# A change to a kernel

A Trainium2 kernel in raw Bass. Each change is traced through the code before it is run; then its result is given, and at the end why.

## The inputs

From the reference program:

~~~python
D_MODEL = 1024
BATCH = 1
SEQ = 256
DEPTH = 2
HEAD_DIM = 64
S5_WIDTH = D_MODEL // 4
S5_GROUP = 16
S5_GROUPS = S5_WIDTH // S5_GROUP
S5_STATE = 64
MOBA_WIDTH = 3 * D_MODEL // 8
MOBA_HEADS = MOBA_WIDTH // HEAD_DIM
GDN_WIDTH = 3 * D_MODEL // 8
GDN_HEADS = GDN_WIDTH // HEAD_DIM
MIX_WIDTH = S5_WIDTH + MOBA_WIDTH + GDN_WIDTH
IN_SIZES = (S5_WIDTH, MOBA_WIDTH, MOBA_WIDTH, MOBA_WIDTH,
            GDN_WIDTH, GDN_WIDTH, GDN_WIDTH, GDN_WIDTH, GDN_HEADS, GDN_HEADS)
IN_COLS = sum(IN_SIZES)
MOBA_BLOCK = 256
MOBA_TOPK = 3
MOBA_QBLOCK = 32
GDN_CHUNK = 64
CONV_WIDTH = 4
D_FF = 7 * D_MODEL // 2
N_EXPERTS = 8
TOP_K = 2
N_DENSE = (DEPTH + 1) // 2
N_MOE = DEPTH // 2
DEEPNORM_ALPHA = (2 * DEPTH) ** 0.25
DEEPNORM_BETA = (8 * DEPTH) ** -0.25
LN_EPS = 1e-5
RMS_EPS = 1e-6
kernel_name = "hymba_s5_moba_gdn_deepnorm_moe"
F32 = jnp.float32
~~~

The reference program's inputs, by name, type and shape:

~~~text
x: float32 [1, 256, 1024]
w_in: float32 [2, 1024, 2956]
w_out: float32 [2, 1024, 1024]
s5_lam_re: float32 [2, 16, 64]
s5_lam_im: float32 [2, 16, 64]
s5_log_dt: float32 [2, 16]
s5_b_re: float32 [2, 16, 64, 16]
s5_b_im: float32 [2, 16, 64, 16]
s5_c_re: float32 [2, 16, 16, 64]
s5_c_im: float32 [2, 16, 16, 64]
s5_d: float32 [2, 16, 16]
s5_glu_w: float32 [2, 256, 256]
s5_glu_b: float32 [2, 256]
gdn_conv_w: float32 [2, 4, 1152]
gdn_a_log: float32 [2, 6]
gdn_dt_bias: float32 [2, 6]
gdn_norm_w: float32 [2, 64]
ln1_g: float32 [2, 1024]
ln1_b: float32 [2, 1024]
ln2_g: float32 [2, 1024]
ln2_b: float32 [2, 1024]
ffn_w_gate: float32 [1, 1024, 3584]
ffn_w_up: float32 [1, 1024, 3584]
ffn_w_down: float32 [1, 3584, 1024]
moe_router: float32 [1, 1024, 8]
moe_w_gate: float32 [1, 8, 1024, 3584]
moe_w_up: float32 [1, 8, 1024, 3584]
moe_w_down: float32 [1, 8, 3584, 1024]
~~~

## The kernel

This version passes the check below. Parts that the changes do not touch are left out, as marked.

~~~python
from contextlib import ExitStack
import numpy as np
import concourse.bass as bass
from concourse import mybir
ALU = mybir.AluOpType
ACT = mybir.ActivationFunctionType
F32 = mybir.dt.float32
F32R = mybir.dt.float32r
I32 = mybir.dt.int32
U32 = mybir.dt.uint32
AX_X = mybir.AxisListType.X
P = 128
D = 1024
T = 256
# ... lines 15 to 19 left out
NH = 6
CH = 64
NC = T // CH
ST = 8
# ... lines 24 to 34 left out
WIN = [(0, 512), (512, 512), (1024, 384), (1408, 512), (1920, 512), (2432, 524)]
# ... lines 36 to 44 left out
AT = {key: r for r, key in enumerate(SEQ)}
# ... lines 46 to 53 left out
CO = {n: 128 * i for i, n in enumerate(_names)} | {n: 128 * len(_names) + 64 * i for i, n in enumerate(_halves)}
# ... lines 55 to 57 left out
def constant_table():
    r = np.arange(P)
    a, b = r[:, None], r[None, :]
    same = (a // CH) == (b // CH)
    c = np.zeros((P, CW), np.float32)
    def put(name, v):
        n = CH if name in _halves else P
# ... lines 65 to 69 left out
    put("ch0", a < CH)
    put("ch1", a >= CH)
    put("ones", 1.0)
    put("causal", np.where(b <= a, 0.0, NEG))
    pos, col = a % CH, r[None, :CH]
# ... lines 75 to 85 left out
PO, PW = {}, 0
for _n, _w in (("lre", L * ST), ("lim", L * ST), ("ldt", L * ST), ("d", L * 2), ("gb", L * 2), ("conv", L * 36),
               ("alog", L * NH), ("dtb", L * NH), ("nw", L * HD), ("c", L * ST * 32), ("router", KT * NE)):
    PO[_n] = PW
# ... lines 90 to 93 left out
A_PHASE = A_ZF + 9248
# ... lines 95 to 98 left out
A_LO = A_HI + PARTS * PIECE
A_HT = A_LO + PARTS * PIECE
A_SG = A_HT + 4096
A_H = A_SG + 1024
# ... lines 103 to 115 stand in the diff
        def sb(name, cols, dt=F32):
            return ctx.enter_context(nc.sbuf_tensor(name, [P, cols], dt))
        sems = {}
        def sem(name):
            sems[name] = ctx.enter_context(nc.semaphore(name))
            return sems[name]
        arena = sb("arena", ARENA)
# ... lines 123 to 128 left out
        par = sb("par", PW)
        score_rows = sb("score_rows", NH * 3 * P)
        lnrow = score_rows[:, 0:2 * D].rearrange("p (g d) -> p g d", g=2)
        phase = arena[:, A_PHASE:A_PHASE + 2 * ST * T]
# ... lines 133 to 137 left out
        ps = ctx.enter_context(nc.psum_tensor("ps", [P, 8, 512], F32))
        def C(name, rows=slice(0, P)):
            return cst[rows, CO[name]:CO[name] + (CH if name in _halves else P)]
# ... lines 141 to 143 left out
        def zs(o, n):
            return arena[:, A_ZS + o:A_ZS + o + n]
        def zf(o, n):
            return arena[:, A_ZF + o:A_ZF + o + n]
        cos_t = phase[:, 0:ST * T].rearrange("p (j t) -> p j t", j=ST)
        sin_t = phase[:, ST * T:2 * ST * T].rearrange("p (j t) -> p j t", j=ST)
        b_mat = zs(O_BP, 512).rearrange("p (t r s) -> p t r s", t=2, r=2)
        c_mat = zs(O_CP, 512).rearrange("p (j r f) -> p j r f", j=ST, r=2)
        mt = [zs(O_M + 1024 * i, 1024) for i in range(4)]
        turns = zs(O_M, 4096).rearrange("p (r k j t) -> p r k j t", r=2, k=2, j=4)
        states = [zs(O_S + 2048 * r, 2048).rearrange("p (j t) -> p j t", j=ST) for r in range(2)]
        uT = zf(O_UT, 512).rearrange("p (f t) -> p f t", f=2)
        gw = zf(O_GW, 512).rearrange("p (k n) -> p k n", k=2)
        ys = zs(O_Y, 512).rearrange("p (f t) -> p f t", f=2)
        sig = zs(O_SIG, 512).rearrange("p (f t) -> p f t", f=2)
# ... lines 159 to 165 stand in the diff
        sq = zs(O_SQ, 1536).rearrange("p (c t) -> p c t", c=6)
        rn = zs(O_RN, 1536).rearrange("p (c t) -> p c t", c=6)
        def by_pair(o):
            return zs(o, 12 * CH).rearrange("p (i c) -> p i c", i=12)
        def kk_col(i):
            return P * (i % 4 if i < 6 else i % 2 if i < 8 else i - 8)
# ... lines 172 to 178 stand in the diff
        kd = zf(O_KD, 768).rearrange("p (b n) -> p b n", b=2)
        up = zf(O_UP, 768).rearrange("p (b n) -> p b n", b=2)
        wT = zf(O_WT, 768).rearrange("p (j t) -> p j t", j=3)
        w_by_chunk = zf(O_WT, 768).rearrange("p (g c s) -> p c g s", g=6, c=2)
        vp = zf(O_VP, 768).rearrange("p (b n) -> p b n", b=2)
        o = zf(O_O, 768).rearrange("p (b n) -> p b n", b=2)
        S = zf(O_ST, 384).rearrange("p (j e) -> p j e", j=3)
# ... lines 186 to 203 left out
        eg, ekl, eS, rsum, rinv = sm(120, 12), sm(132, 12), sm(144, 24), sm(180, 12), sm(192, 12)
# ... lines 205 to 222 left out
        proj_psum, proj_evac = sem("proj_psum"), sem("proj_evac")
        s5_step, s5_reduced, s5_sines = sem("s5_step"), sem("s5_reduced"), sem("s5_sines")
        phase_ready, c_ready = sem("phase_ready"), sem("c_ready")
        s5_params = sem("s5_params")
        bu_psum, bu_used, states_ready = sem("bu_psum"), sem("bu_used"), sem("states_ready")
        y_psum, y_sum, y_gelu, glu_psum, glu_sig = (sem(n) for n in ("y_psum", "y_sum", "y_gelu", "glu_psum",
                                                                      "glu_sig"))
        glu_bias = sem("glu_bias")
        sc_psum, sc_evac, sc_max, sc_exp, sc_norm = (sem(n) for n in ("sc_psum", "sc_evac", "sc_max", "sc_exp",
                                                                       "sc_norm"))
# ... lines 233 to 235 left out
        turned_back, turned, conv_v, z_silu = sem("turned_back"), sem("turned"), sem("conv_v"), sem("z_silu")
# ... lines 237 to 243 left out
        kv_psum, kv_evac = sem("kv_psum"), sem("kv_evac")
# ... lines 245 to 248 left out
        s_zero, ws_psum, qs_psum, vp_ready, su_psum, s_ready, qs_used = (
            sem(n) for n in ("s_zero", "ws_psum", "qs_psum", "vp_ready", "su_psum", "s_ready", "qs_used"))
# ... lines 251 to 265 left out
        dve_step, act_step, pool_step = sem("dve_step"), sem("act_step"), sem("pool_step")
# ... lines 267 to 273 left out
        class Order:
# ... lines 275 to 279 left out
            def wait(self):
                if self.n:
                    self.eng.wait_ge(self.s, self.n)
            def then(self, ins):
                self(ins)
                self.wait()
        def in_chunk(l, c):
            c0, n = WIN[c]
# ... lines 288 to 306 left out
        def _(sp):
# ... lines 308 to 346 left out
            def tokens_of(i, turned=None):
                rows = xg_rows[bass.ds(i * P, P), :] if not isinstance(i, int) else xg_rows[i * P:(i + 1) * P, :]
                if turned is not None:
                    sp.wait_ge(xg_psum, turned)
# ... lines 351 to 394 left out
        def phase_table(eng, step, l):
# ... lines 396 to 399 left out
            step.wait()
            cur, nxt = (pr, pi), (qr, qi)
            k = 1
            tmp = score_rows[:, 0:2048] if l else zs(O_M, 2048)
            while k < T:
                a = tmp[:, 0:ST * k].rearrange("p (j t) -> p j t", j=ST)
                b = tmp[:, 1024:1024 + ST * k].rearrange("p (j t) -> p j t", j=ST)
                cb = cur[0].unsqueeze(2).to_broadcast([P, ST, k])
                sb_ = cur[1].unsqueeze(2).to_broadcast([P, ST, k])
                step(tt(a, cos_t[:, :, 0:k], cb, ALU.mult))
                step(tt(b, sin_t[:, :, 0:k], sb_, ALU.mult))
                step.wait()
                step(tt(cos_t[:, :, k:2 * k], a, b, ALU.subtract))
                step.wait()
                step(tt(a, cos_t[:, :, 0:k], sb_, ALU.mult))
                step(tt(b, sin_t[:, :, 0:k], cb, ALU.mult))
                if 2 * k < T:
# ... lines 417 to 419 left out
                    step.wait()
                    step(tt(nxt[0], t0, t1, ALU.subtract))
                    step(eng.tensor_scalar(nxt[1], nxt[1], 2.0, None, ALU.mult))
                step.wait()
                last = tt(sin_t[:, :, k:2 * k], a, b, ALU.add)
                if 2 * k < T:
                    step(last)
                    step.wait()
# ... lines 428 to 430 left out
        def turn_forward(eng, step, t):
            tt = eng.tensor_tensor
            cs = cos_t[:, 4 * t:4 * t + 4, :].rearrange("p j t -> p (j t)")
            sn = sin_t[:, 4 * t:4 * t + 4, :].rearrange("p j t -> p (j t)")
            out_s = [states[r][:, 4 * t:4 * t + 4, :].rearrange("p j t -> p (j t)") for r in range(2)]
            step(tt(mt[0], mt[1], cs, ALU.mult))
            step.then(tt(mt[2], mt[3], sn, ALU.mult))
            step.then(tt(out_s[0], mt[0], mt[2], ALU.subtract))
            step(tt(mt[0], mt[3], cs, ALU.mult))
            step.then(tt(mt[2], mt[1], sn, ALU.mult))
            return tt(out_s[1], mt[0], mt[2], ALU.add)
        @block.gpsimd
        def _(pool):
            step = Order(pool, pool_step)
            pool.dma_start(cst[:, C_REV:CW], consts[:, C_REV:CW]).then_inc(tail_loaded, 16)
            pool.dma_start(par[:, :], params).then_inc(par_loaded, 16)
            pool.wait_ge(slot_loaded[0], 16)
            pool.dma_start(cst[:, P:C_REV], consts[:, P:C_REV]).then_inc(cst_loaded, 16)
            pool.dma_start(b_mat, s5_b[0]).then_inc(b_loaded, 16)
            pool.dma_start(gw, glu_w[0]).then_inc(glu_loaded, 16)
            for l in range(L):
                if l:
# ... lines 453 to 459 stand in the diff
                for c in range(6, 9):
                    pool.wait_ge(proj_evac, 13 * l + (13 if c == 8 else 10))
                    for w in range(4):
                        cb = cw[:, c, w:w + 1].to_broadcast([P, T])
                        if w == 0:
                            step.then(pool.tensor_tensor(qkv[:, c, :], cin[:, c, 0:T], cb, ALU.mult))
                            continue
                        step.then(pool.tensor_tensor(ctmp, cin[:, c, w:w + T], cb, ALU.mult))
                        ins = pool.tensor_tensor(qkv[:, c, :], qkv[:, c, :], ctmp, ALU.add)
                        if (c, w) == (8, 3):
# ... lines 470 to 475 stand in the diff
                    pool.wait_ge(la_ready, 3 * l + g + 1)
                    ij = slice(4 * g, 4 * g + 4)
                    ins = pool.tensor_tensor(M[1][:, ij, :], LA[:, ij, 1, :],
                                             C("lv1").unsqueeze(1).to_broadcast([P, 4, CH]), ALU.mult)
# ... lines 480 to 482 left out
                for v in range(2, 6):
# ... lines 484 to 488 left out
                    pool.tensor_tensor(M[v % 2], LA[:, :, 1, :],
                                       C(f"lv{v}").unsqueeze(1).to_broadcast([P, 12, CH]), ALU.mult)\
# ... lines 491 to 513 left out
        def _(act):
# ... lines 515 to 540 left out
            def expert(i, entries, r0, more):
                def turned(j):
# ... lines 543 to 574 left out
            for l in range(L):
# ... lines 576 to 579 left out
                if l == 0:
                    act.wait_ge(par_loaded, 16)
                    af(s5s[:, 0:16], par[:, PO["ldt"]:PO["ldt"] + 16], ACT.Exp).then_inc(s5_step, 1)
                    af(nA, par[:, PO["alog"]:PO["alog"] + 12], ACT.Exp).then_inc(nA_exp, 1)
# ... lines 584 to 588 left out
                def evac(n, *pairs):
                    act.wait_ge(proj_psum, 13 * l + n + 1)
                    for k, (dst, src) in enumerate(pairs):
                        ins = af(dst, src, ACT.Copy)
                        if k == len(pairs) - 1:
                            ins.then_inc(proj_evac, 1)
# ... lines 595 to 598 left out
                evac(0, (uT, ps[:, 4, :]))
# ... lines 600 to 607 left out
                for h in range(NH):
                    for b, (c0, n) in enumerate(((0, P), (P, T))):
                        af(sc[:, h, c0:c0 + n], sc[:, h, c0:c0 + n], ACT.Exp, bias=nmax[:, 6 * b + h:6 * b + h + 1],
                           accum_out=rsum[:, 6 * b + h:6 * b + h + 1]).then_inc(sc_exp, 1)
# ... lines 612 to 619 left out
                for q, bank in enumerate((3, 6, 7)):
# ... lines 621 to 631 left out
                step.wait()
# ... lines 633 to 640 left out
                af(ekl, ekl, ACT.Exp).then_inc(gs_exp, 1)
                for q, bank in enumerate((0, 4)):
                    act.wait_ge(gb_psum, 2 * l + q + 1)
                    af(dt_[:, 6 * q:6 * q + 6, :], ps[:, bank, 0:384].rearrange("p (i c) -> p i c", i=6), ACT.Exp)\
# ... lines 645 to 650 stand in the diff
                act.wait_ge(proj_evac, 13 * (l + 1))
                af(zt, zt, ACT.Silu).then_inc(z_silu, 1)
                for n in range(15):
                    act.wait_ge(a_psum, 15 * l + n + 1)
# ... lines 655 to 659 left out
                    if n == 5:
                        for q, bank in enumerate((0, 4, 7)):
                            act.wait_ge(kv_psum, 3 * l + q + 1)
                            af(zf(O_KV + 512 * q, 512), ps[:, bank, :], ACT.Copy).then_inc(kv_evac, 1)
# ... lines 664 to 667 left out
                act.wait_ge(y_sum, l + 1)
                af(ys, ys, ACT.Gelu_apprx_tanh).then_inc(y_gelu, 1)
# ... lines 670 to 719 left out
        def _(dve):
            v_ = nc.vector
            tt, ts, stt = v_.tensor_tensor, v_.tensor_scalar, v_.scalar_tensor_tensor
# ... lines 723 to 725 left out
            def s5_parameters():
# ... lines 727 to 744 left out
                stt(ahalf, half, -1.0, half, ALU.mult, ALU.max).then_inc(s5_reduced, 1)
# ... lines 746 to 765 left out
                step.then(tt(den, t1, t2, ALU.add))
                step.then(v_.reciprocal(den, den))
                step(tt(t1, xr, lre, ALU.mult))
                step.then(tt(t2, xi, lim, ALU.mult))
                step.then(tt(t1, t1, t2, ALU.add))
# ... lines 771 to 776 left out
                ts(gbh[:, :], par[:, PO["gb"]:PO["gb"] + 4], 0.5, None, ALU.mult).then_inc(glu_bias, 1)
                dve.wait_ge(nA_exp, 1)
                step.then(ts(nA, nA, -1.0, None, ALU.mult))
            def c_padded(l):
                cc = par[:, PO["c"] + 256 * l:PO["c"] + 256 * (l + 1)].rearrange("p (j r f) -> p j r f", j=ST, r=2)
                fr, fi = (s5s[:, 16 * k + 8 * l:16 * k + 8 * l + 8].unsqueeze(2).to_broadcast([P, ST, 16])
                          for k in (18, 19))
                t = [mt[0][:, 128 * k:128 * (k + 1)].rearrange("p (j f) -> p j f", j=ST) for k in range(4)]
                step(v_.memset(c_mat, 0.0))
# ... lines 786 to 789 left out
                for half in range(2):
                    rows, own = slice(64 * half, 64 * half + 64), slice(16 * half, 16 * half + 16)
                    step(tt(c_mat[rows, :, 0, own], t[0][rows], t[1][rows], ALU.subtract))
                    ins = stt(c_mat[rows, :, 1, own], t[2][rows], -1.0, t[3][rows], ALU.mult, ALU.subtract)
                    if half == 0:
                        step(ins)
                ins.then_inc(c_ready, 1)
                dve.wait_ge(c_ready, l + 1)
                step.wait()
            def convolve(l, first):
                cw = par[:, PO["conv"] + 36 * l:PO["conv"] + 36 * (l + 1)].rearrange("p (c w) -> p c w", c=9)
                dve.wait_ge(proj_evac, 13 * l + 7 + first // 2)
                for c in (first, first + 1):
                    step.then(ts(qkv[:, c, :], cin[:, c, 0:T], cw[:, c, 0:1], None, ALU.mult))
                    for w in range(1, 4):
                        ins = stt(qkv[:, c, :], cin[:, c, w:w + T], cw[:, c, w:w + 1], qkv[:, c, :],
                                  ALU.mult, ALU.add)
                        if w == 3 and c % 3 == 2:
                            ins.then_inc(conv_done, 1)
                        else:
                            step.then(ins)
            def s5_rotate(l, t):
                if t:
                    dve.wait_ge(turned, l + 1)
                dve.wait_ge(bu_psum, 2 * l + t + 1)
                for a, bank in enumerate(((6, 0), (6, 2))[t]):
                    two = slice(4 * t + 2 * a, 4 * t + 2 * a + 2)
                    bu = ps[:, bank:bank + 2, :].rearrange("p j (r t) -> p j r t", r=2)
                    for k, table in enumerate((cos_t, sin_t)):
                        turned_by = turns[:, :, k, 2 * a:2 * a + 2, :].rearrange("p r j t -> p j r t")
                        ins = tt(turned_by, bu, table[:, two, :].unsqueeze(2).to_broadcast([P, 2, 2, T]), ALU.mult)
# ... lines 821 to 825 left out
                step.wait()
                step(tt(mt[0], mt[0], mt[3], ALU.add))
                step.then(tt(mt[2], mt[2], mt[1], ALU.subtract))
            def s5_recur(l, t):
                for jj in range(4):
                    r0 = 16 * 20 + 8 * l + 4 * t + jj
                    rad = s5s[:, r0:r0 + 1].to_broadcast([P, T])
# ... lines 833 to 846 stand in the diff
                    for c in range(2):
                        xc = x[:, b, 512 * c:512 * (c + 1)]
                        if banks is not None:
                            sum_of(2 * b + c)
                            step.then(stt(xc, xc, ALPHA, ps[:, banks[2 * b + c], :], ALU.mult, ALU.add))
                        step(v_.bn_stats(stats[:, 6 * c:6 * c + 6], xc))
                    if b and between is not None:
                        between()
                    step.wait()
                    if b:
                        dve.wait_ge(ln_std, NB * n + b)
                    v_.bn_aggr(mvar, stats).then_inc(ln_var, 1)
                    dve.wait_ge(ln_var, NB * n + b + 1)
                    step.then(stt(x[:, b, :], x[:, b, :], mvar[:, 0:1], lnrow[:, 0, :], ALU.subtract, ALU.mult))
                    dve.wait_ge(ln_std, NB * n + b + 1)
                    step.then(v_.reciprocal(rstd, std[:, b:b + 1]))
                    s_done = out_ready if n == 3 else x_ready
                    stt(x[:, b, :], x[:, b, :], rstd, lnrow[:, 1, :], ALU.mult, ALU.add).then_inc(s_done, 1)
                    dve.wait_ge(s_done, (0 if n == 3 else NB * n) + b + 1)
            def x_transposed(n, banks):
                for q in range(2, 4):
                    dve.wait_ge(xt_psum, 4 * n + q + 1)
                    v_.tensor_copy(xT[:, 2 * q:2 * q + 2, :], ps[:, banks[q], :]).then_inc(xt_dve, 1)
# ... lines 870 to 894 left out
            def expert(i, entries, r0, more):
                def turned(j):
# ... lines 897 to 899 left out
                for r, (w, j, p) in enumerate(entries, r0):
# ... lines 901 to 909 left out
                    if (w, p) == ("D", 0) and (more or j < FC - 1):
                        turned(j + 1)
                if entries is OPENING:
                    turned(0)
# ... lines 914 to 918 left out
            for l in range(L):
                x_transposed(2 * l, (0, 1, 6, 7))
                if l == 0:
                    dve.wait_ge(par_loaded, 16)
                    s5_parameters()
                    phase_table(v_, step, 0)
# ... lines 925 to 929 left out
                step(v_.memset(cin[:, :, 0:3], 0.0))
                s5_rotate(l, 0)
                s5_recur(l, 0)
                convolve(l, 0)
                for h in range(NH):
                    bank = (2, 3, 0, 1, 4, 5)[h]
                    dve.wait_ge(sc_psum, NH * l + h + 1)
                    step(stt(sc[:, h, 0:P], ps[:, bank, 0:P], SCALE, C("causal"), ALU.mult, ALU.add))
                    step(ts(sc[:, h, P:2 * P], ps[:, bank, P:2 * P], SCALE, None, ALU.mult))
                    stt(sc[:, h, 2 * P:3 * P], ps[:, bank, 2 * P:3 * P], SCALE, C("causal"), ALU.mult, ALU.add)\
                        .then_inc(sc_evac, 1)
                dve.wait_ge(sc_evac, NH * (l + 1))
                step.wait()
                step(v_.tensor_reduce(nmax[:, 0:6], sc[:, :, 0:P], AX_X, ALU.max))
# ... lines 944 to 951 stand in the diff
                tt(qkv[:, 3:6, :], qkv[:, 3:6, :], rn[:, 3:6, :], ALU.mult).then_inc(qk_ready, 1)
                dve.wait_ge(proj_evac, 13 * l + 12)
                x3 = xx.rearrange("p (b h) -> p b h", b=2)
# ... lines 955 to 966 stand in the diff
                step.then(tt(x3, x3, na, ALU.mult))
                v_.tensor_copy(by_bh(g_i), xx.rearrange("p (b j r) -> p b j r", b=2, j=3)).then_inc(g_ready, 1)
                dve.wait_ge(g_ready, l + 1)
                tt(tg, C("cumc").unsqueeze(1).to_broadcast([P, 12, CH]), g_i.unsqueeze(2).to_broadcast([P, 12, CH]),
                   ALU.mult).then_inc(tg_ready, 1)
# ... lines 972 to 985 stand in the diff
                dve.wait_ge(dt_exp, 2 * (l + 1))
                step.then(tt(dt_, dt_, beta.unsqueeze(2).to_broadcast([P, 12, CH]), ALU.mult))
                for g, filled in enumerate((2, 3, 3)):
                    dve.wait_ge(kk_psum, 3 * l + filled)
                    ij = slice(4 * g, 4 * g + 4)
                    for bank, i0, n in (((3, 0, 4),), ((6, 4, 2), (1, 6, 2)), ((7, 8, 4),))[g]:
                        ins = tt(LA[:, i0:i0 + n], ps[:, bank, 0:P * n].rearrange("p (i w c) -> p i w c", i=n, w=2),
                                 dt_[:, i0:i0 + n, :].unsqueeze(2).to_broadcast([P, n, 2, CH]), ALU.mult)
                        if i0 == 4:
                            step(ins)
# ... lines 996 to 1001 stand in the diff
                    ij = slice(4 * g, 4 * g + 4)
                    dve.wait_ge(m0_ready, 3 * l + g + 1)
                    tt(U[:, ij, :], idb, M[0][:, ij, :], ALU.subtract).then_inc(u_ready, 1)
                    dve.wait_ge(t_psum, 3 * l + g + 1)
# ... lines 1006 to 1008 left out
                step(v_.tensor_copy(xT[:, 2:4, :], ps[:, 0, :]))
                v_.tensor_copy(xT[:, 4, :], ps[:, 4, 0:T]).then_inc(pv_evac, 1)
                def by_decay(dst, by):
                    h4 = "p (j r d) -> p j r d"
                    for b in range(NB):
                        step(tt(dst[:, b, :].rearrange(h4, j=3, r=2), kv[:, 0, b, :].rearrange(h4, j=3, r=2),
                                by_bh(by)[:, b].unsqueeze(3).to_broadcast([P, 3, 2, HD]), ALU.mult))
                for v in range(5):
                    for g in range(3):
# ... lines 1018 to 1023 left out
                        step.wait()
# ... lines 1025 to 1028 left out
                        step.then(tt(ekl, ekl, beta, ALU.mult))
                    if v == 2:
                        dve.wait_ge(kv_evac, 3 * (l + 1))
                        by_decay(kg, eg)
                    if v == 3:
# ... lines 1034 to 1039 stand in the diff
                def mixed(b):
                    dve.wait_ge(ot_psum, NB * l + b + 1)
                    v_.tensor_copy(xT[:, 5:8, b * P:(b + 1) * P],
                                   ps[:, 3 + b, 0:384].rearrange("p (j t) -> p j t", j=3)).then_inc(mix_ready, 1)
                for n in range(NC):
# ... lines 1045 to 1050 left out
                    for r in range(2 if n < NC - 1 else 0):
                        hr = slice(64 * r, 64 * r + 64)
                        by = eS.rearrange("p (c r j b) -> p c b r j", c=2, r=2, j=3)[hr, c, b, r]
                        step(tt(S[hr, :, hr], S[hr, :, hr], by.unsqueeze(2).to_broadcast([64, 3, HD]), ALU.mult))
                    tt(o[rows, b, :].rearrange("p (j r d) -> p j r d", j=3, r=2),
                       ps[rows, 4, 0:384].rearrange("p (j r d) -> p j r d", j=3, r=2),
                       by_bh(eg)[rows, b].unsqueeze(3).to_broadcast([64, 3, 2, HD]), ALU.mult).then_inc(qs_used, 1)
                    if n < NC - 1:
                        dve.wait_ge(su_psum, (NC - 1) * l + n + 1)
                        step.wait()
                    for r in range(2 if n < NC - 1 else 0):
                        hr = slice(64 * r, 64 * r + 64)
                        tt(S[hr, :, hr], S[hr, :, hr],
                           ps[hr, 6, 0:384].rearrange("p (j e) -> p j e", j=3)[:, :, hr], ALU.add)\
                            .then_inc(s_ready, 1)
                    if c:
                        dve.wait_ge(qs_used, NC * l + n + 1)
                        dve.wait_ge(av_psum, NB * l + b + 1)
                        tt(o[:, b, :], o[:, b, :], ps[:, 7, 0:384], ALU.add).then_inc(o_ready, 1)
                    if n < NC - 1:
                        dve.wait_ge(s_ready, 2 * ((NC - 1) * l + n + 1))
                    if n == 0:
                        dve.wait_ge(glu_sig, 2 * (l + 1))
                        step.then(stt(sig, sig, 1.0, ys, ALU.add, ALU.mult))
                        ts(xT[:, 0:2, :], sig, 0.5, None, ALU.mult).then_inc(mix_ready, 1)
                        dve.wait_ge(z_silu, l + 1)
                        step(tt(zt.rearrange("p b (h d) -> p (b h) d", h=NH), zt.rearrange("p b (h d) -> p (b h) d", h=NH),
                                pc("nw", l, HD).unsqueeze(1).to_broadcast([P, 12, HD]), ALU.mult))
# ... lines 1079 to 1085 left out
                    o3 = o[:, b, :].rearrange("p (h d) -> p h d", h=NH)
                    dve.wait_ge(o_sq, NB * l + b + 1)
                    v_.tensor_reduce(ss[:, 6 * b:6 * b + 6], osq[:, b, :].rearrange("p (h d) -> p h d", h=NH),
                                     AX_X, ALU.add).then_inc(o_ss, 1)
                    dve.wait_ge(o_std, NB * l + b + 1)
                    step.then(v_.reciprocal(rsum[:, 6 * b:6 * b + 6], ss[:, 6 * b:6 * b + 6]))
                    step.then(tt(o3, o3, rsum[:, 6 * b:6 * b + 6].unsqueeze(2).to_broadcast([P, NH, HD]), ALU.mult))
# ... lines 1093 to 1133 left out
            tt(sel_, oh1, oh2, ALU.add).then_inc(sel_ready, 1)
# ... lines 1135 to 1149 left out
            ts(row_of[:, 2:4], m2, float(P * NE), None, ALU.add).then_inc(rows_ready, 1)
            step.wait()
            dve.wait_ge(rows_ready, 1)
            step.then(v_.tensor_reduce(m1[:, 0:1], ps[:, 1, 16:24], AX_X, ALU.max))
            v_.tensor_copy(count_i[:, 0:1], m1[:, 0:1]).then_inc(route_ready, 1)
# ... lines 1155 to 1164 left out
            v_.memset(m1, 0.0).then_inc(y_all, 1)
# ... lines 1166 to 1172 left out
        def _(pe):
            mm, tr = nc.tensor.matmul, nc.tensor.transpose
            def chunk(l, c):
                pe.wait_ge(slot_loaded[c % SLOTS], 16 * (2 * l + c // SLOTS + 1))
            def transpose_x(n, banks, blocks=range(NB)):
                for b in blocks:
# ... lines 1179 to 1182 left out
                    for k in range(KT):
                        if n == 1:
                            dst = by_block(2 * b + k // 4)[:, k % 4, :]
                        else:
                            c0 = (k % 2) * T + b * P
# ... lines 1188 to 1318 left out
            for l in range(L):
# ... lines 1320 to 1336 left out
                def s5_in(t):
                    for r in range(2):
                        for jj, bank in enumerate(((6, 7, 0, 1), (6, 7, 2, 3))[t]):
                            rows = slice(32 * jj, 32 * jj + 32)
                            ins = mm(ps[:, bank, r * T:(r + 1) * T], b_mat[rows, t, r, :], uT[rows, t, :], start=True,
# ... lines 1342 to 1344 left out
                pe.wait_ge(proj_evac, 13 * l + 1)
                s5_in(0)
                chunk(l, 2)
                pe.wait_ge(proj_evac, 13 * l + 2)
# ... lines 1349 to 1356 left out
                pe.wait_ge(proj_evac, 13 * l + 6)
                for h in range(NH):
                    bank = (2, 3, 0, 1, 4, 5)[h]
                    j, rows = h // 2, slice(64 * (h % 2), 64 * (h % 2) + 64)
                    mm(ps[:, bank, 0:P], qkm[rows, j, 0:P], qkm[rows, 3 + j, 0:P], start=True, stop=True)
                    mm(ps[:, bank, P:3 * P], qkm[rows, j, P:T], qkm[rows, 3 + j, :], start=True, stop=True)\
                        .then_inc(sc_psum, 1)
                pe.wait_ge(proj_evac, 13 * l + 8)
                pe.wait_ge(sc_evac, NH * l + 2)
                s5_in(1)
                chunk(l, 4)
                pe.wait_ge(sc_evac, NH * l + 4)
# ... lines 1369 to 1373 left out
                pe.wait_ge(sc_evac, NH * (l + 1))
                tokens(5, ZAB, w[5], P, 0).then_inc(proj_psum, 1)
                pe.wait_ge(sq_done, l + 1)
                pe.wait_ge(bu_used, 2 * l + 2)
                for q, bank in enumerate((3, 6, 7)):
                    mm(ps[:, bank, :], C("same"), sq[:, 2 * q:2 * q + 2, :], start=True, stop=True)\
# ... lines 1380 to 1395 stand in the diff
                    j, b = divmod(jb, 2)
                    for r in range(2):
                        i = 6 * r + jb
                        rows = slice(64 * r, 64 * r + 64)
                        for c in range(2):
                            toks = slice(b * P + c * CH, b * P + (c + 1) * CH)
                            ins = mm(ps[chunk_rows(c), 3 if i < 4 else 6 if i < 6 else 1 if i < 8 else 7, kk_col(i):kk_col(i) + P]
# ... lines 1403 to 1407 left out
                pe.wait_ge(proj_evac, 13 * (l + 1))
                for q, name in enumerate(("cum", "same", "ch0", "ch1")):
                    ins = mm(ps[:, 2, 12 * q:12 * q + 12], C(name), g_i, start=True, stop=True)
                ins.then_inc(gs_psum, 1)
                for q, bank in enumerate((0, 4)):
                    decay = ps[:, bank, 0:384].rearrange("p (i c) -> p i c", i=6)
                    mm(decay, ident, C("neguc").unsqueeze(1).to_broadcast([P, 6, CH]), start=True, stop=False)
                    mm(decay, C("ncum"), g_i[:, 6 * q:6 * q + 6].unsqueeze(2).to_broadcast([P, 6, CH]), start=False,
                       stop=False)
                    if q == 0:
                        pe.wait_ge(tg_ready, l + 1)
                    mm(decay, C("same"), tg[:, 6 * q:6 * q + 6, :], start=False, stop=True).then_inc(gb_psum, 1)
# ... lines 1420 to 1427 stand in the diff
                        ins = tr(ps[:, (2, 5)[h % 2], q * P:(q + 1) * P], sc[:, h, q * P:(q + 1) * P], ident)
                    ins.then_inc(pt_psum, 1)
                pe.wait_ge(pt_evac, NH * (l + 1))
                pe.wait_ge(dt_exp, 2 * (l + 1))
                for h in range(NH):
                    j, rows = h // 2, slice(64 * (h % 2), 64 * (h % 2) + 64)
                    bank, c0 = ((0, 0), (0, T), (4, 0))[j]
                    vc = slice(h * HD, (h + 1) * HD)
                    mm(ps[rows, bank, c0:c0 + P], mv[:, 0, vc], pT[:, h, 0:P], start=True, stop=True)
                    mm(ps[rows, bank, c0 + P:c0 + T], mv[:, 0, vc], pT[:, h, P:2 * P], start=True, stop=False)
                    ins = mm(ps[rows, bank, c0 + P:c0 + T], mv[:, 1, vc], pT[:, h, 2 * P:3 * P], start=False,
                             stop=True)
                ins.then_inc(pv_psum, 1)
                for g in range(3):
                    pe.wait_ge(m0_ready, 3 * l + g + 1)
                    for i in range(4):
                        for c in range(2):
                            rows = chunk_rows(c)
                            ins = mm(ps[rows, (3, 6, 7)[g], i * CH:(i + 1) * CH], M[0][rows, 4 * g + i, :],
# ... lines 1447 to 1449 left out
                for v in range(5):
                    pe.wait_ge(m_ready, 5 * l + v + 1)
                    for g in range(3):
# ... lines 1453 to 1459 left out
                        for i in range(4 * g, 4 * g + 4):
                            c0 = (i % 4) * CH
                            for c in range(2):
                                rows = chunk_rows(c)
                                ins = mm(ps[rows, (2, 5)[n % 2], c0:c0 + CH], M[(v + 1) % 2][rows, i, :],
                                         Tm[rows, i, :], start=True, stop=True)
                        ins.then_inc(a_psum, 1)
                    for g in range(3):
                        n = 3 * v + g
                        pe.wait_ge(a_evac, 15 * l + n + 1)
                        for i in range(4 * g, 4 * g + 4):
                            c0 = (i % 4) * CH
                            for c in range(2 if v < 4 else 0):
                                rows = chunk_rows(c)
                                mm(ps[rows, (1, 3, 6)[g], c0:c0 + CH], U[rows, i, :], A[rows, i, :], start=True,
                                   stop=True)
                            for c in range(2):
                                rows = chunk_rows(c)
                                ins = mm(ps[rows, (1, 3, 6)[g], 256 + c0:256 + c0 + CH], A[rows, i, :], U[rows, i, :],
                                         start=True, stop=True)
                        ins.then_inc(xy_psum, 1)
                    if v == 0:
                        pe.wait_ge(silu_done, 3 * (l + 1))
                        pe.wait_ge(pv_evac, l + 1)
                        pe.wait_ge(t_ready, 3 * (l + 1))
                        for n in range(12):
                            wh, b, j = n // 6, (n // 3) % 2, n % 3
                            ins = tr(ps[:, (0, 4, 7)[n // 4], (n % 4) * P:(n % 4 + 1) * P],
# ... lines 1488 to 1493 stand in the diff
                pe.wait_ge(kv_evac, 3 * (l + 1))
                for jb in range(6):
                    j, b = divmod(jb, 2)
                    for c in range(2):
                        rows = chunk_rows(c)
                        for r in range(2):
                            ins = mm(ps[64 * r:64 * r + 64, c, jb * CH:(jb + 1) * CH],
# ... lines 1501 to 1503 left out
                for b in range(NB):
                    for h in range(NH):
                        i = 6 * (h % 2) + 2 * (h // 2) + b
                        for c in range(2):
                            rows = chunk_rows(c)
                            ins = mm(ps[rows, (2, 5)[b], h * HD:(h + 1) * HD], U[rows, i, :],
# ... lines 1510 to 1513 left out
                for f in range(2):
                    for k in range(2):
                        ins = mm(ps[:, 7, f * T:(f + 1) * T], gw[:, k, f * P:(f + 1) * P], ys[:, k, :],
# ... lines 1517 to 1520 left out
                def project(k, bank_at, first, final):
                    b, c = divmod(bank_at, 2)
                    return mm(ps[:, (0, 1, 2, 5)[bank_at], :], xT[:, k, b * P:(b + 1) * P],
                              wo[k // 4][:, k % 4, 512 * c:512 * (c + 1)], start=first, stop=final)
                for n in range(NC):
                    b, c = divmod(n, 2)
                    rows = slice(64 * c, 64 * c + 64)
                    toks = slice(n * CH, (n + 1) * CH)
                    if n:
                        pe.wait_ge(s_ready, 2 * ((NC - 1) * l + n))
                    for j in range(3):
                        ins = mm(ps[rows, 3, j * P:(j + 1) * P], wT[:, j, toks], S[:, j, :], start=True, stop=True)
# ... lines 1533 to 1535 left out
                    for j in range(3):
                        ins = mm(ps[rows, 4, j * P:(j + 1) * P], qkv[:, j, toks], S[:, j, :], start=True, stop=True)
                    ins.then_inc(qs_psum, 1)
                    pe.wait_ge(vp_ready, NC * l + n + 1)
                    for j in range(3 if n < NC - 1 else 0):
                        ins = mm(ps[:, 6, j * P:(j + 1) * P], kd[rows, b, j * P:(j + 1) * P],
# ... lines 1542 to 1544 left out
                    if c:
# ... lines 1546 to 1549 left out
                        for h in range(NH):
                            i = 6 * (h % 2) + 2 * (h // 2) + b
                            for cc in range(2):
                                mine = chunk_rows(cc)
                                ins = mm(ps[mine, 7, h * HD:(h + 1) * HD], LA[mine, i, 0, :],
# ... lines 1555 to 1596 left out
            mm(ps[:, 1, 16:24], C("ones"), sel_[:, 8:16], start=False, stop=True).then_inc(pos_psum, 1)
# ... lines 1598 to 1605 left out
def kernel(x, w_in, w_out, s5_lam_re, s5_lam_im, s5_log_dt, s5_b_re, s5_b_im, s5_c_re, s5_c_im, s5_d, s5_glu_w,
# ... lines 1607 to 1625 left out
    par = np.zeros((P, PW), f32)
# ... lines 1627 to 1655 left out
~~~

## The check

Each version is built for the chip and then run in the instruction-level simulator with its race detector on. The run must end, and the outputs must be finite and agree with the reference within bounds. A version can fail by a data race, a semaphore race, a deadlock, NaN or inf, wrong values, a read of memory that it has not written, or a refusal by the build. The simulator fills memory that was never written with NaN and refuses most reads of bytes that still belong to an earlier tile. The race detector takes semaphore waits and drains, with what follows from them, as order. Queue order serves between TensorE's matmuls and transposes, except in the row-tile case below; on another engine it does not order a compute instruction's write after an earlier compute instruction's read, whatever the distance. It also counts as data races, when nothing orders them, two engines on one PSUM bank and 32-partition quadrant, reads included; two matmuls from different row tiles of one tiling mode into one bank and quadrant; and two Pool instructions in which different Q7 cores both read or both write the same 16 partitions, the cores being counted from each operand's start partition. A wait on an engine's compute instruction covers its earlier compute instructions. Most reads of SBUF or PSUM bytes last written under another tensor's name are refused, padding included.

## Change 1, to the kernel above

~~~diff
--- before.py
+++ after.py
@@ -103,13 +103,13 @@
 A_PK = A_H + 1024
 assert A_PK + 1024 <= A_PHASE
 O_BP, O_CP, O_M, O_S = 0, 2304, 4352, 8448
-O_PT = 8448
-O_LA, O_U, O_DT, O_T, O_A, O_MM = 0, 1536, 2304, 3072, 4608, 6144
-O_SQ, O_RN, O_TG = 512, 2816, 7680
+O_LA, O_U, O_DT, O_T, O_A, O_MM = 0, 1536, 2816, 3584, 4608, 7680
+O_SQ, O_RN, O_TG = 512, 2816, 512
 O_Y, O_SIG = 11264, 12032
 O_QKV, O_Z = 0, 2304
 O_UT, O_QKM, O_MV, O_CIN, O_GW = 3072, 3584, 5120, 5888, 8736
 O_KV, O_KG, O_KD, O_UP, O_WT, O_VP, O_O, O_ST = 3072, 4608, 5376, 6144, 6912, 7680, 8448, 3072
+O_M0 = 6144
 def build(nc, x_in, w_in, w_out, consts, params, s5_b, glu_w, ln, wg, wu, wd, mg, mu, md, zeros, xg_rows, y_rows, out):
     ctx = ExitStack()
     with ctx:
@@ -159,7 +159,7 @@
         qkm = zf(O_QKM, 1536).rearrange("p (t n) -> p t n", t=6)
         mv = zf(O_MV, 768).rearrange("p (b n) -> p b n", b=2)
         sc = score_rows[:, :].rearrange("p (h n) -> p h n", h=NH)
-        pT = zs(O_PT, 2304).rearrange("p (h n) -> p h n", h=NH)
+        pT = phase[:, 0:2304].rearrange("p (h n) -> p h n", h=NH)
         qkv = zf(O_QKV, 2304).rearrange("p (c t) -> p c t", c=9)
         zt = zf(O_Z, 768).rearrange("p (b n) -> p b n", b=2)
         cin = zf(O_CIN, 9 * 259).rearrange("p (c t) -> p c t", c=9)
@@ -172,7 +172,7 @@
         def chunk_rows(c):
             return slice(CH * c, CH * (c + 1))
         tg, dt_, U, Tm, A = by_pair(O_TG), by_pair(O_DT), by_pair(O_U), by_pair(O_T), by_pair(O_A)
-        M = [by_pair(O_MM), by_pair(O_MM + 1536)]
+        M = [zf(O_M0, 12 * CH).rearrange("p (i c) -> p i c", i=12), by_pair(O_MM)]
         LA = zs(O_LA, 24 * CH).rearrange("p (i w c) -> p i w c", i=12, w=2)
         kv = zf(O_KV, 1536).rearrange("p (w b n) -> p w b n", w=2, b=2)
         kg = zf(O_KG, 768).rearrange("p (b n) -> p b n", b=2)
@@ -453,7 +453,7 @@
                     pool.wait_ge(piece_used, NP)
                     pool.dma_start(b_mat, s5_b[1]).then_inc(b_loaded, 16)
                     pool.dma_start(gw, glu_w[1]).then_inc(glu_loaded, 16)
-                pool.wait_ge(turned_back, l + 1)
+                pool.wait_ge(turned_back, 2 * l + 1)
                 pool.wait_ge(phase_ready, l + 1)
                 turn_forward(pool, step, 0).then_inc(turned, 1)
                 cw = par[:, PO["conv"] + 36 * l:PO["conv"] + 36 * (l + 1)].rearrange("p (c w) -> p c w", c=9)
@@ -470,6 +470,8 @@
                             ins.then_inc(conv_v, 1)
                         else:
                             step.then(ins)
+                pool.wait_ge(turned_back, 2 * l + 2)
+                turn_forward(pool, step, 1).then_inc(states_ready, 1)
                 pool.wait_ge(pt_psum, NH * (l + 1))
                 pool.dma_start(lnrow, ln[2 * l].partition_broadcast(P)).then_inc(ln_loaded, 16)
                 for g in range(3):
@@ -645,6 +647,8 @@
                         .then_inc(dt_exp, 1)
                 for h in range(NH):
                     act.wait_ge(pt_psum, NH * l + h + 1)
+                    if h == 0:
+                        act.wait_ge(states_ready, l + 1)
                     af(pT[:, h, :], ps[:, (2, 5)[h % 2], 0:384], ACT.Copy).then_inc(pt_evac, 1)
                 act.wait_ge(conv_v, l + 1)
                 af(qkv[:, 6:9, :], qkv[:, 6:9, :], ACT.Silu).then_inc(silu_done, 1)
@@ -833,14 +837,10 @@
                     for k in range(2):
                         ins = v_.tensor_tensor_scan(mt[2 * k + 1][:, jj * T:(jj + 1) * T], rad,
                                                     mt[2 * k][:, jj * T:(jj + 1) * T], 0.0, ALU.mult, ALU.add)
-                        if (jj, k, t) == (3, 1, 0):
+                        if (jj, k) == (3, 1):
                             ins.then_inc(turned_back, 1)
                         else:
                             step(ins)
-                if t:
-                    step.wait()
-                    turn_forward(v_, step, 1).then_inc(states_ready, 1)
-                    dve.wait_ge(states_ready, l + 1)
             def norm(n, banks, sum_of, between=None):
                 for b in range(NB):
                     dve.wait_ge(ln_loaded, 16 * (n + 1))
@@ -944,8 +944,8 @@
                 step.then(v_.tensor_reduce(nmax[:, 6:12], sc[:, :, P:3 * P], AX_X, ALU.max))
                 ts(nmax, nmax, -1.0, None, ALU.mult).then_inc(sc_max, 1)
                 convolve(l, 2)
+                convolve(l, 4)
                 s5_rotate(l, 1)
-                convolve(l, 4)
                 s5_recur(l, 1)
                 dve.wait_ge(nrm_ready, l + 1)
                 step(stt(qkv[:, 0:3, :], qkv[:, 0:3, :], SCALE, rn[:, 0:3, :], ALU.mult, ALU.mult))
@@ -955,12 +955,6 @@
                 step(ts(ab[:, :, 6:12], ab[:, :, 6:12], -80.0, None, ALU.max))
                 step.then(tt(x3, ab[:, :, 0:6], pc("dtb", l, NH).unsqueeze(1).to_broadcast([P, 2, NH]), ALU.add))
                 stt(l1, xx, -1.0, xx, ALU.mult, ALU.max).then_inc(gate_in, 1)
-                dve.wait_ge(sc_exp, 2 * NH * (l + 1))
-                step.then(v_.reciprocal(rinv, rsum))
-                for b, (c0, n) in enumerate(((0, P), (P, T))):
-                    tt(sc[:, :, c0:c0 + n], sc[:, :, c0:c0 + n],
-                       rinv[:, 6 * b:6 * b + 6].unsqueeze(2).to_broadcast([P, NH, n]), ALU.mult)\
-                        .then_inc(sc_norm, 1)
                 dve.wait_ge(gate_ln, 2 * (l + 1))
                 step.then(stt(xx, xx, 0.0, l1, ALU.max, ALU.add))
                 na = nA[:, NH * l:NH * (l + 1)].unsqueeze(1).to_broadcast([P, 2, NH])
@@ -972,14 +966,12 @@
                 dve.wait_ge(beta_exp, l + 1)
                 step.then(ts(beta, beta, 1.0, None, ALU.add))
                 step.then(v_.reciprocal(beta, beta))
-                dve.wait_ge(y_psum, l + 1)
-                for f in range(2):
-                    stt_out = stt(ys[:, f, :], uT[:, f, :], par[:, PO["d"] + 2 * l + f:PO["d"] + 2 * l + f + 1],
-                                  ps[:, 5, f * T:(f + 1) * T], ALU.mult, ALU.add)
-                    if f:
-                        stt_out.then_inc(y_sum, 1)
-                    else:
-                        step.then(stt_out)
+                dve.wait_ge(sc_exp, 2 * NH * (l + 1))
+                step.then(v_.reciprocal(rinv, rsum))
+                for b, (c0, n) in enumerate(((0, P), (P, T))):
+                    tt(sc[:, :, c0:c0 + n], sc[:, :, c0:c0 + n],
+                       rinv[:, 6 * b:6 * b + 6].unsqueeze(2).to_broadcast([P, NH, n]), ALU.mult)\
+                        .then_inc(sc_norm, 1)
                 dve.wait_ge(gs_evac, l + 1)
                 tt(ekl, gsum[:, 12:24], gsum[:, 0:12], ALU.subtract).then_inc(gs_dve, 1)
                 idb = C("idc").unsqueeze(1).to_broadcast([P, 4, CH])
@@ -996,6 +988,8 @@
                     ins.then_inc(la_ready, 1)
                     dve.wait_ge(la_ready, 3 * l + g + 1)
                     step.wait()
+                    if g == 0:
+                        dve.wait_ge(conv_v, l + 1)
                     tt(M[0][:, ij, :], LA[:, ij, 1, :], C("lv0").unsqueeze(1).to_broadcast([P, 4, CH]), ALU.mult)\
                         .then_inc(m0_ready, 1)
                 for g in range(3):
@@ -1034,6 +1028,14 @@
                         by_decay(kd, ekl)
                         step.wait()
                         v_.memset(S, 0.0).then_inc(s_zero, 1)
+                        dve.wait_ge(y_psum, l + 1)
+                        for f in range(2):
+                            stt_out = stt(ys[:, f, :], uT[:, f, :], par[:, PO["d"] + 2 * l + f:PO["d"] + 2 * l + f + 1],
+                                          ps[:, 7, f * T:(f + 1) * T], ALU.mult, ALU.add)
+                            if f:
+                                stt_out.then_inc(y_sum, 1)
+                            else:
+                                step.then(stt_out)
                 for b in range(NB):
                     dve.wait_ge(up_psum_, NB * l + b + 1)
                     v_.tensor_copy(up[:, b, :], ps[:, (2, 5)[b], 0:384]).then_inc(up_evac, 1)
@@ -1380,16 +1382,6 @@
                         .then_inc(nrm_psum, 1)
                 tokens(4, ZAB, w[5], P, 1).then_inc(proj_psum, 1)
                 features(2, 0, w[5], 0).then_inc(proj_psum, 1)
-                pe.wait_ge(c_ready, l + 1)
-                pe.wait_ge(turned, l + 1)
-                pe.wait_ge(states_ready, l + 1)
-                pe.wait_ge(proj_evac, 13 * l + 11)
-                for f in range(2):
-                    for r in range(2):
-                        for q in range(4):
-                            ins = mm(ps[32 * q:32 * q + 32, 5, f * T:(f + 1) * T], c_mat[:, 4 * f + q, r, :],
-                                     states[r][:, 4 * f + q, :], start=(r == 0), stop=(r == 1))
-                ins.then_inc(y_psum, 1)
                 pe.wait_ge(qk_ready, l + 1)
                 pe.wait_ge(nrm_ln, 3 * (l + 1))
                 for jb in range(6):
@@ -1420,8 +1412,6 @@
                 pe.wait_ge(sc_norm, 2 * (l + 1))
                 pe.wait_ge(gs_evac, l + 1)
                 for h in range(NH):
-                    if h == 1:
-                        pe.wait_ge(y_sum, l + 1)
                     if h >= 2:
                         pe.wait_ge(pt_evac, NH * l + h - 1)
                     for q in range(3):
@@ -1488,6 +1478,17 @@
                                      qkv[:, 3 + 3 * wh + j, b * P:(b + 1) * P], ident)
                             if n % 4 == 3:
                                 ins.then_inc(kv_psum, 1)
+                    if v == 2:
+                        pe.wait_ge(c_ready, l + 1)
+                        pe.wait_ge(turned, l + 1)
+                        pe.wait_ge(states_ready, l + 1)
+                        pe.wait_ge(kv_evac, 3 * (l + 1))
+                        for f in range(2):
+                            for r in range(2):
+                                for q in range(4):
+                                    ins = mm(ps[32 * q:32 * q + 32, 7, f * T:(f + 1) * T], c_mat[:, 4 * f + q, r, :],
+                                             states[r][:, 4 * f + q, :], start=(r == 0), stop=(r == 1))
+                        ins.then_inc(y_psum, 1)
                 pe.wait_ge(xy_used, 15 * (l + 1))
                 pe.wait_ge(a_evac, 15 * (l + 1))
                 pe.wait_ge(s_zero, l + 1)
~~~

### Trace

1. The hunks in order.
 - Offsets: `O_PT` goes. New ranges are U zs 1536..2304, DT 2816..3584, T 3584..4352, A 4608..5376, M[1] 7680..8448, TG 512..1280. `O_M0 = 6144` is in zf.
 - pT moves to `phase[:, 0:2304]`.
 - M becomes zf 6144..6912 plus zs 7680..8448.
 - Pool waits `turned_back` at `2 * l + 1`, and later at `2 * l + 2` before a second `turn_forward` that increments `states_ready`.
 - ACT waits `states_ready` before its first pT copy.
 - `s5_recur` increments `turned_back` for both t and no longer turns forward itself.
 - `convolve(l, 4)` now precedes `s5_rotate(l, 1)`.
 - The softmax normalisation moves later on DVE.
 - The y sum moves to v == 3, reading bank 7 instead of bank 5.
 - DVE waits `conv_v` before its first M[0].
 - PE's y matmuls move to v == 2 into bank 7. The waits on `proj_evac` at `13 * l + 11` and, at h == 1, on `y_sum` go.

2. `turned_back` counts. Layer 0, t = 0 gives 1 and t = 1 gives 2; layer 1 gives 3 and 4. Pool waits 1, 2, 3, 4. `s5_rotate(l, 1)` waits `turned` at l + 1, which pool raises before any wait that needs t = 1. No cycle arises, and each value has one increment behind it.

3. Does pool's second turn race over mt (zs 4352..8448)? The increment sits on the last scan, (jj, k) = (3, 1), and a wait on it covers the earlier scans. DVE used to wait `states_ready` there and no longer does. Among the later users of mt bytes are A (4608..5376, after `a_psum`) and M[1] (7680..8448, written by pool itself). `step.then(tt(mt[2], mt[1], sn, ALU.mult))` waits past the last mt[3] read before M[1] is written. PE's first a matmuls wait `m_ready`, raised by pool after the turn, so A's writer is ordered too.

4. pT at phase 0..2304 covers all of cos_t (0..2048) and the head of sin_t. Pool's second turn reads both tables. ACT holds at h == 0 for `act.wait_ge(states_ready, l + 1)`, which orders all six copies after those reads. The refill of the tables for layer 1 is in omitted lines and is not judged.

5. TG at 512..1280 overlays sq (512..2048) and LA (0..1536). PE's last read of sq precedes `nrm_psum`; DVE waits `nrm_ready` before it writes tg. PE reads tg for `gb_psum`, ACT follows with `dt_exp`, and DVE writes LA only after `dve.wait_ge(dt_exp, 2 * (l + 1))`. b_mat at 0..512 was last read for `bu_psum`, which DVE waited in `s5_rotate(l, 1)`.

6. DT and T overlay rn (2816..4352). DVE's two multiplies by rn end in `qk_ready`; PE waits it before kk, and gb comes later, so ACT's DT write is ordered. c_mat (2304..2816) is now clear of both U and DT, which it must be since it is read at v == 2. states (8448..12544) no longer hold pT. ys (11264..11776) lies inside states[1], but it is written after the `y_psum` wait.

7. M[0] at zf 6144..6912 covers parts of cin channels 0..3 and equals up's range. DVE's reads of channels 0..3 are passed by later `step.then` waits in `convolve`; pool's channels 6..8 start at 5888 + 6 * 259 = 7442. `dve.wait_ge(conv_v, l + 1)` also covers pool. up is written after `up_psum`, behind PE's last M[0] read.

8. Bank 7 for y: PE waits `kv_evac` at 3 * (l + 1), so ACT's reads of the kv transposes in bank 7 are finished. DVE reads only after `y_psum`. ACT performs the kv copies at n == 5, which belongs to v = 1, so PE at v = 2 gets its count. Bank 5 at h = 1 of the pt transposes no longer meets y data, so the removed `y_sum` wait is not needed for that; `pe.wait_ge(proj_evac, 13 * (l + 1))` covers the projection wait.

9. What does the moved y sum read? It reads `uT[:, f, :]`, and `uT = zf(O_UT, 512)` with `O_UT` = 3072, so the bytes are zf 3072..3584. f = 0 reads 3072..3328 and f = 1 reads 3328..3584. `O_KV` = 3072 with 1536 columns, and `O_ST` = 3072 with 384 columns. So uT, kv and S share a start. These constants are unchanged, but the sum formerly ran before kv was filled.

10. Run it at v = 3. ACT has already written kv 3072..4608 (`kv_evac`), and DVE waited for that at v == 2. Then `by_decay(kd, ekl)`, `step.wait()`, `v_.memset(S, 0.0).then_inc(s_zero, 1)` zeroes 3072..3456. Next come `dve.wait_ge(y_psum, l + 1)` and the stt for f = 0, reading 3072..3328, which the memset has just written.

11. Does anything order that read after the memset? The memset increments `s_zero` and not step; DVE does not wait `s_zero` there. `y_psum` comes from PE matmuls at v == 2, whose waits are `c_ready`, `turned`, `states_ready` and `kv_evac`; PE waits `s_zero` only after the v loop. So the y count does not depend on the memset. The preceding `step.wait()` is issued before the memset. The Trainium skill's VectorE page states that the per-op drain does not make a same-engine read-after-write safe. The write and the read are unordered: a data race on 256 columns of each partition, on every schedule. f = 1 comes after `step.then(stt_out)`, so it is past the memset by that wait.

12. Values: even if ordered, f = 0 would multiply d by zeros, and f = 1 by zeros in 3328..3456 and kv data in 3456..3584, instead of u. The result is finite but wrong, visible only when outputs are compared. All these bytes are in `arena` and written, so no refusal for unwritten memory follows.

13. Ranking: the unwaited memset followed by an overlapping read occurs in layer 0 on every run, and the race detector meets it before any output is compared. The lost uT is equally certain but shows at the end. The forecast is a data race, with wrong values as the alternative.

Verdict before the run: it fails with a data race (chance of passing: 3 in 100).

### Result

The version failed with a data race.

~~~text
RaceCondition: Single-core race (core 0)
READ(arena) without proper synchronization with prior op WRITE(arena) which is DVE instruction #282, but this READ is only synchronized with DVE instructions through #281.
Prior Instruction I-3310 : DVE Memset wait:S[dve_step]>=229 out=[dt.float32@arena_set+34432:[[44704, 128], [1, 384]]] mode=Const constant=0  update:S[s_zero]++1
Current Instruction I-3312 : DVE TensorScalarPtr wait:S[y_psum]>=1 out=[dt.float32@arena_set+30080:[[44704, 128], [1, 256]]] in=[dt.float32@arena_set+34432:[[44704, 128], [1, 256]], dt.float32@par_set+48:[[856, 128], [1, 1]], dt.float32@ps_set+3584:[[4096, 128], [1, 256]]] op0=AluOpType.mult reverse0=False op1=AluOpType.add reverse1=False apply_transpose=False is_tensor_scalar_addr=False is_scalar_tensor_tensor=True is_tensor_tensor_scan=False negate_second_output=False  update:S[dve_step]++1
~~~

## Trying a fix

Steps 9 to 12 found it: Memset I-3310, DVE #282, updates only `s_zero`, and I-3312 reads `uT` on the same 256 columns, ordered only through #281. A repair must keep u past the kv copies; a wait alone leaves zeros and kv data.

~~~diff
--- before.py
+++ after.py
@@ -180,4 +180,5 @@
         up = zf(O_UP, 768).rearrange("p (b n) -> p b n", b=2)
         wT = zf(O_WT, 768).rearrange("p (j t) -> p j t", j=3)
+        u_kept = zf(O_WT, 512).rearrange("p (f t) -> p f t", f=2)
         w_by_chunk = zf(O_WT, 768).rearrange("p (g c s) -> p c g s", g=6, c=2)
         vp = zf(O_VP, 768).rearrange("p (b n) -> p b n", b=2)
@@ -991,4 +992,5 @@
                     if g == 0:
                         dve.wait_ge(conv_v, l + 1)
+                        step(v_.tensor_copy(u_kept, uT))
                     tt(M[0][:, ij, :], LA[:, ij, 1, :], C("lv0").unsqueeze(1).to_broadcast([P, 4, CH]), ALU.mult)\
                         .then_inc(m0_ready, 1)
@@ -1031,5 +1033,5 @@
                         dve.wait_ge(y_psum, l + 1)
                         for f in range(2):
-                            stt_out = stt(ys[:, f, :], uT[:, f, :], par[:, PO["d"] + 2 * l + f:PO["d"] + 2 * l + f + 1],
+                            stt_out = stt(ys[:, f, :], u_kept[:, f, :], par[:, PO["d"] + 2 * l + f:PO["d"] + 2 * l + f + 1],
                                           ps[:, 7, f * T:(f + 1) * T], ALU.mult, ALU.add)
                             if f:
~~~

The copy precedes `pv_evac`, hence ACT's kv writes. Its target, zf 6912..7424, holds only spent cin columns, starts where M[0] ends and stops below channel 6 at 7442. Later step waits order the copy before the sum, and wT needs the final U, made after it. The remaining risks are an unprinted tile in that range and the unprinted refill of the phase tables over pT, both judged less likely than a pass. Chance of passing: 79 in 100.

The patched version passed the check.

The run confirms that the kept u reaches the y sum and that no race, in either layer, was hidden behind the first; the patched version was not run on a chip. The patch cures the fault for one extra 512-column DVE copy per layer, and keeps every move of the change. That `wT` needs the final `U` rests on left-out operands. The copy could also stand just after `convolve(l, 4)`, once a wait covers the reads of `cin` there; the last of them raises `conv_done` and not the step semaphore. That place was not run.

## Why change 1 failed

The rule is the check's: a wait on an engine's compute instruction covers that one and its earlier compute instructions, so a step wait issued before the memset cannot cover it. The VectorE page likewise says that the drain does not make a same-engine read-after-write safe.

A chip would be harmed whichever way the race fell: ACT's `kv` copies have already replaced u (not run). Before the change the sum came earlier, and PE's `y_sum` wait at h == 1 put the `kv` transposes, and so those copies, after it.

The trace in hindsight. The forecast of a data race was right. Step 11 decided it, and it holds: it took the memset's semaphore, the missing DVE wait and the sources of `y_psum` together. Steps 9 and 10, which also hold, supply the shared start and the columns of f = 0.

Step 12's second fault, the lost u, follows from the code but was not run; the patched version reads a copy taken before the `kv` copies, so it does not have it. Step 3 rests partly on a left-out line, the one that raises `m_ready`, and step 4 leaves the table refill aside. The patched version keeps the change's other hunks and passed, which closes the check's side of the doubts in steps 2 to 8.

To carry over. When a read is moved later past other phases that reuse its arena offset, list every buffer that overlaps its range and check that none is filled before the read. Check too which semaphore the nearest writer on the same engine raises, and whether the reader is ordered after it, by a wait for it or for a later compute instruction of that engine, by an explicit drain, or by what follows from these.
